# A change to a kernel

A Trainium2 kernel in raw Bass. Each change is traced through the code before it is run; then its result is given, and at the end why.

## The inputs

From the reference program:

~~~python
D_MODEL = 1024
BATCH = 1
SEQ = 256
DEPTH = 2
N_A_LAYERS = DEPTH // 2
N_B_LAYERS = DEPTH - N_A_LAYERS
RMS_EPS = 1e-6
GATED_NORM_EPS = 1e-5
SSM_EXPAND = 2
SSM_D_INNER = SSM_EXPAND * D_MODEL
SSM_HEAD_DIM = 64
SSM_N_HEADS = SSM_D_INNER // SSM_HEAD_DIM
SSM_N_GROUPS = 8
SSM_D_STATE = 128
SSM_CONV = 4
SSM_CHUNK = 128
SSM_CONV_DIM = SSM_D_INNER + 2 * SSM_N_GROUPS * SSM_D_STATE
SSM_IN_DIM = SSM_D_INNER + SSM_CONV_DIM + SSM_N_HEADS
ATT_PATTERNS = ((128, 1), (512, 4), (2048, 16))
ATT_N_GROUPS = len(ATT_PATTERNS)
ATT_HEAD_DIM = 128
ATT_HEADS_PER_GROUP = 8
ATT_KV_HEADS_PER_GROUP = 2
ATT_Q_DIM = ATT_N_GROUPS * ATT_HEADS_PER_GROUP * ATT_HEAD_DIM
ATT_KV_DIM = ATT_N_GROUPS * ATT_KV_HEADS_PER_GROUP * ATT_HEAD_DIM
ATT_OUT_DIM = ATT_HEADS_PER_GROUP * ATT_HEAD_DIM
ROPE_DIM = ATT_HEAD_DIM // 4
ROPE_THETA = 500000.0
FFN_DIM = 2816
FFN_CONV = 3
CHUNK = 64
RET_HEADS = 4
RET_QK_DIM = 256
RET_V_DIM = 512
RET_QK_W = RET_HEADS * RET_QK_DIM
def setup_inputs(seed=0):
    out = dict(first_inputs(seed))
    for name, value in second_inputs(seed + 1).items():
        if name != "x":
            out[name + "_2"] = value
    return out
def setup_inputs(seed=0):
    import zlib
    import numpy as np
    out = dict(_drawn_inputs(seed))
    spreads = {}
    factors = {'ssm_conv_b': 2.733,
     'ssm_d': 5.885,
     'ssm_norm': 3.941,
     'kv_norm': 8.0,
     'b_norm': 8.0,
     'ffn_norm': 3.376,
     'b_gate_2': 8.0,
     'ret_gn_g_2': 6.129,
     'conv_ln_g_2': 5.001,
     'conv_ln_b_2': 5.593,
     'b_conv_out_2': 3.33,
     'norm_xattn_g_2': 8.0,
     'norm_mem_g_2': 8.0,
     'norm_ffn_g_2': 2.776,
     'ffn_dw_b_2': 4.089,
     'norm_final_g_2': 2.842}
    for name, (base, spread) in spreads.items():
        noise = np.random.default_rng([zlib.crc32(name.encode()), seed]).standard_normal(out[name].shape)
        drawn = base * np.exp(spread * noise) if base else spread * noise
        out[name] = __import__('jax').numpy.asarray(drawn.astype(out[name].dtype))
    for name, factor in factors.items():
        out[name] = (out[name] * factor).astype(out[name].dtype)
    return out
~~~

## The kernel

This version passes the check below. Parts that the changes do not touch are left out, as marked.

~~~python
from contextlib import ExitStack, contextmanager
import numpy as np
import concourse.bass as bass
import concourse.mybir as mybir
F32 = mybir.dt.float32
F32R = mybir.dt.float32r
I32 = mybir.dt.int32
ACT = mybir.ActivationFunctionType
ALU = mybir.AluOpType
AX_X = mybir.AxisListType.X
P = 128
T = 256
TT = T // P
D = 1024
DC = D // P
SSM_IN = 2048
SSM_C = SSM_IN // P
HEADS_S, HEAD_S = 32, 64
# ... lines 19 to 26 left out
ROPE = 32
ROPE_PAIRS = ATT_G * (ATT_KV + ATT_H) // 2
RH, RQK, RV = 4, 256, 512
RCHUNK = 64
CTAPS = 31
XH, XHD = 4, 256
LAYERS2 = 2
NORM_PIECES = 4
NEG = -1.0e30
ROUND = 1.5 * 2.0 ** 23
TURN_PARTS = (6.28125, 2029.0 / 2 ** 20, float(np.float32(2 * np.pi - 6.28125 - 2029.0 / 2 ** 20)))
HALF_TURN = float(np.nextafter(np.float32(np.pi), np.float32(0)))
WIDE = 2048
NARROW = (FC // 2) * P
RAW = 5
HI = 3
# ... lines 43 to 49 stand in the diff
    s += [("up_a", "feat", DC, FC, 0), ("down", "pair", FC // 2, 16, DC)]
    s += [("att_k", "feat", DC, 3, 0), ("att_v", "tok", DC, 3, DC), ("att_q", "feat", DC, 12, 2 * DC)]
    s += [("att_o", "feat", DC, 4, 0)]
    s += [("up_a", "feat", DC, FC, 0), ("down", "pair", FC // 2, 16, DC)]
    for _ in range(LAYERS2):
        s += [("glu", "feat", DC, 8, MIXER_AT), ("ret_q", "feat", DC, 4, MIXER_AT), ("ret_k", "feat", DC, 4, MIXER_AT),
              ("ret_v", "tok_pair", DC // 2, 8, MIXER_AT), ("ret_g", "feat", DC, 8, MIXER_AT),
              ("gates", "feat", DC, 8, MIXER_AT), ("ret_out", "deep", 16, 8, RET_AT), ("mem_k", "feat", DC, 4, MEM_AT), ("conv_out", "feat", DC, 4, CONV_AT),
              ("mix", "feat", DC, 4, MIX_AT)]
        s += [("mem_q", "feat", DC, 4, XN_AT), ("mem_v", "tok_pair", DC // 2, 4, MEM_AT), ("mem_o", "feat", DC, 4, HEADS_AT)]
        s += [("up_b", "feat", DC, FC, 0), ("down", "pair", FC // 2, 16, DC)]
    return s
class Seg:
    def __init__(self, name, kind, nk, units, chunk0, base, at):
        self.name, self.kind, self.nk, self.units, self.chunk0 = name, kind, nk, units, chunk0
        self.base, self.at = base, at
        self.size = NARROW if kind == "pair" else WIDE
def plan():
    segs, base, rows = [], 0, {WIDE: 0, NARROW: 0}
    for name, kind, nk, units, chunk0 in segments():
        s = Seg(name, kind, nk, units, chunk0, base, 0)
# ... lines 71 to 78 left out
        n, first = 0, s.base + s.peel
# ... lines 80 to 100 left out
class Engine:
# ... lines 102 to 110 left out
    def passed(self, sem, n):
        self.seen[sem] = self.seen.get(sem, 0) + n
# ... lines 113 to 119 left out
        before = dict(self.seen)
# ... lines 121 to 128 left out
    def sweep(self, seg, body, steps=None):
        for u in range(seg.peel):
            body(u, u)
        first = seg.peel
# ... lines 133 to 139 left out
def build(nc, dram):
# ... lines 141 to 143 left out
    elsewhere = (base_of("att_o")[0] + 2,)
    col, ncol = column_names()
    with ExitStack() as ctx:
# ... lines 147 to 158 left out
        in_hi, in_lo = in_both[:, :, 0], in_both[:, :, 1]
# ... lines 160 to 170 left out
        ARENA = 14400
# ... lines 172 to 182 left out
        xn = view(ARENA - 2048, DC, T)
# ... lines 184 to 247 left out
        acc_free = sem("acc_free")
# ... lines 249 to 263 left out
        inh_ready = sem("inh_ready")
        in_ready = sem("in_ready")
# ... lines 266 to 342 left out
        def walk():
# ... lines 344 to 349 left out
            take.next = lambda: left[0]
            return take
        n = NORM_PIECES
        pieces = [("norm", n), ("groups", GROUPS_S), ("norm", n), ("hid", FC)]
        pieces += [("norms", 2 * n), ("heads", ATT_H), ("norm", n), ("hid", FC)]
        pieces += LAYERS2 * [("norm", n), ("ret", 8), ("memory", n), ("conv", 2), ("mix", 4), ("xheads", XH),
                             ("norm", n), ("hid", FC)]
        piece, made, count = {}, {}, {"all": 0, "vector": 0, "pool": 0}
        for name, n in pieces:
            maker = "pool" if name in ("groups", "hid", "ret", "mix") else "vector"
            piece.setdefault(name, []).append(count["all"])
            made.setdefault(name, []).append(count[maker])
            count["all"] += n
# ... lines 363 to 369 stand in the diff
        def weights(g):
            return w_hi[g % HI], w_lo[g % RAW]
        def banks_of(g):
            return [acc[g % 4][:, m * T:(m + 1) * T] for m in range(2)]
        def scaled_units(nth):
            return EARLY * (nth + 1 - (nth > 4) - (nth > 7))
        def unit_bank(seg, j):
            return acc[(seg.base + j) % (2 if seg.name == "att_q" else 4)]
        def slots(first, n):
            at = first % IN_CHUNKS
            return slice(at, at + n)
        def wide_banks(g):
            first = g - g % 2
# ... lines 383 to 389 left out
        def stages(*first_stack, second):
            for stage in first_stack:
                stage()
            for l in range(LAYERS2):
                for stage in second(l):
                    stage()
# ... lines 396 to 402 left out
        def _(sp):
# ... lines 404 to 421 left out
            def rows(g):
# ... lines 423 to 430 left out
                for half in range(2):
                    sp.dma_start(e_off[g % 3][half * HEAD_S:(half + 1) * HEAD_S].rearrange("p (c l) -> p c l", c=2),
                                 src[1:2].rearrange("a (c k l) -> a k c l", c=2, k=2)[:, half].broadcast_to([HEAD_S, 2, P])
# ... lines 434 to 455 left out
            for s in segs:
# ... lines 457 to 460 left out
                if s.name == "up_a" and layer == 0 and s.base < 50:
# ... lines 462 to 471 left out
        def _(pe):
# ... lines 473 to 475 left out
            def parts(name, nth, n, each, low, per=1, first=0):
                high, made_low = piece[name][nth] + first, made[name][nth] + first
                return [(range(each * p, each * (p + 1)), high + per * (p + 1), low, made_low + per * (p + 1)) for p in range(n)]
            def units(name, second_half=None, after=None, needs=None, bank=None, within=None, early=None, early_at=0, stats=None, wide_tail=False):
# ... lines 480 to 484 left out
                def body(u, j):
# ... lines 486 to 498 left out
                    elif seg.name in ("up_a", "up_b") and j >= TWO_FROM:
# ... lines 500 to 503 left out
                    if seg.name == "att_q" and j >= 2:
# ... lines 505 to 507 left out
                    def product(m, k, w, moving, start=False, stop=False):
                        first = early_at if early is not None and j < EARLY else seg.chunk0
# ... lines 510 to 516 left out
                    if seg.name in ("up_a", "up_b") and TWO_FROM <= j < TWO_TO:
                        banks = two_banks(seg, j)
                        def both_inputs(m, ks):
                            for k in ks:
                                ins = mm(banks[m][:], hi[:, k, m * P:(m + 1) * P], in_both[:, seg.chunk0 + k].rearrange("p a l -> p (a l)"),
# ... lines 522 to 525 left out
                        for m in range(2):
                            for k in range(nk):
                                mm(banks[m][:, 0:T], lo[:, k, m * P:(m + 1) * P], in_hi[:, seg.chunk0 + k, :], start=False, stop=False)
                        for m in range(2):
                            last = both_inputs(m, range(1, nk))
                    elif side_by_side(seg.name, j, seg.units):
                        begins, ends = not (pair and j % 2), not pair or j % 2 == 1
                        def both_parts(ks):
                            for k in ks:
                                first = seg.chunk0 - (22 if seg.name == "ssm_out" and k >= 14 else 0)
# ... lines 536 to 543 left out
                        for k in range(nk):
                            if pair and j % 2 and k == nk - 3:
                                pe.wait_ge(gin_ready, second_half)
                            last = product(0, k, lo, in_hi)
                        if ends:
                            last = both_parts(range(1 if begins else 0, nk))
                    elif early == -1 and j == 0:
                        for m in range(tiles):
                            for k in range(nk):
# ... lines 553 to 561 left out
                                product(m, k, hi, in_hi, start=k == 0)
                            for k in range(nk):
                                if m == 0:
                                    pe.wait_ge(early_lo, k + 1)
                                product(m, k, hi, in_lo)
                            for k in range(nk):
# ... lines 568 to 571 left out
                                last = product(m, k, lo, in_hi, stop=k == nk - 1)
                    elif early is not None and j < EARLY:
                        for m in range(tiles):
                            for k in range(nk):
                                if j == 0 and m == 0:
                                    pe.wait_ge(early_hi, DC * (early + 1) + k + 1)
                                product(m, k, hi, in_hi, start=k == 0)
                                product(m, k, lo, in_hi)
                            for k in range(nk):
                                if j == 0 and m == 0:
                                    pe.wait_ge(early_lo, DC * (early + 1) + k + 1)
                                last = product(m, k, hi, in_lo, stop=k == nk - 1)
# ... lines 584 to 588 left out
                            if j == EARLY - 1 and m == 0 and early == -1:
                                pe.wait_ge(ssm_in, 16 * 3)
                                pe.wait_ge(val_ready, NORM_PIECES)
                                dt_products(0)
                    elif needs and j == (0 if early is None else EARLY):
                        for m in range(tiles):
                            for chunks, high, _, _ in needs:
                                if m == 0:
                                    pe.wait_ge(inh_ready, high)
                                for k in chunks:
                                    product(m, k, hi, in_hi, start=k == 0)
                                    product(m, k, lo, in_hi)
                            for chunks, _, low_sem, low in needs:
                                if m == 0:
                                    pe.wait_ge(low_sem, low)
                                for k in chunks:
                                    last = product(m, k, hi, in_lo, stop=k == nk - 1)
                    else:
                        for m in range(tiles):
                            for k in range(nk):
                                if pair and j % 2 and k == nk - 3:
                                    pe.wait_ge(gin_ready, second_half)
                                product(m, k, hi, in_hi, start=k == 0 and not (halves and j % 2))
                                product(m, k, hi, in_lo)
                                last = product(m, k, lo, in_hi, stop=k == nk - 1 and not (halves and j % 2 == 0))
# ... lines 614 to 618 left out
                def groups(u, pieces):
# ... lines 620 to 625 left out
                    for ready, signal in ((0, 1), (2, 3)):
                        for piece_of in pieces:
                            pe.wait_ge(inh_ready if ready == 0 else piece_of[2], piece_of[signal])
                            for k in piece_of[0]:
                                c = seg.chunk0 + k - (22 if k >= 14 else 0)
                                out = acc[g % 4][:, 0:T]
                                if ready == 0:
                                    mm(out, hi[:, k, :], in_hi[:, c, :], start=k == 0, stop=False)
                                    mm(out, lo[:, k, :], in_hi[:, c, :], start=False, stop=False)
                                else:
                                    last = mm(out, hi[:, k, :], in_lo[:, c, :], start=False, stop=k == nk - 1)
# ... lines 637 to 639 left out
            def some_chunks(seg, u, ks, back, high, low, low_sem=in_ready):
# ... lines 641 to 644 left out
                    pe.wait_ge(acc_free, g - back)
                hi, lo = (w[:].rearrange("p (k n) -> p k n", k=DC) for w in weights(g))
                pe.wait_ge(inh_ready, high)
                pe.wait_ge(low_sem, low)
                for m in range(2):
                    out, at = acc[g % 4][:, m * T:(m + 1) * T], slice(m * P, (m + 1) * P)
                    for k in ks:
                        c = seg.chunk0 + k
                        mm(out, hi[:, k, at], in_hi[:, c, :], start=k == 0 and m == 0, stop=False)
                        mm(out, hi[:, k, at], in_lo[:, c, :], start=False, stop=False)
                        last = mm(out, lo[:, k, at], in_hi[:, c, :], start=False, stop=k == DC - 1 and m == 1)
                if ks[-1] == DC - 1:
                    last.then_inc(unit_done, 1)
# ... lines 658 to 664 stand in the diff
                E.wait(sum_ready, 1 + DC)
                mm(pA[:, 0:T], ones[:], ssum, start=True, stop=True).then_inc(ssum_ready, 1)
            def two_norm_stats():
                E.wait(sum_ready, 1 + DC)
                pe.wait_ge(twice_ready, 1)
                mm(pA[:, T:2 * T], ones[:], ssum2, start=True, stop=True)
                mm(pA[:, 0:T], ones[:], ssum, start=True, stop=True).then_inc(ssum_ready, 1)
            def ssd_first(g):
                pe.wait_ge(silu_ready, 2 * g + 2)
                if g:
                    pe.wait_ge(m_v, g)
                    pe.wait_ge(copy_a, g)
                for t in range(TT):
# ... lines 678 to 684 left out
            def ssd_second(g):
# ... lines 686 to 690 left out
                for t in range(TT):
                    for h in range(4):
                        c, half = h // 2, h % 2 * HEAD_S
                        last = mm(pC[half:half + HEAD_S, (2 * c + t) * P:(2 * c + t + 1) * P], xdt[:, t, h, :],
# ... lines 695 to 719 left out
            def dt_products(t):
                for k in range(DC):
                    last = mm(pB[:, t * HEADS_S:(t + 1) * HEADS_S], xn[:, k, t * P:(t + 1) * P], w_dt[:, k, :],
# ... lines 723 to 727 left out
            def mamba():
# ... lines 729 to 762 left out
                E.passed(in_ready, NORM_PIECES)
                project("xbc", after=first_half, needs=parts("norm", 0, NORM_PIECES, DC // NORM_PIECES, in_ready),
                        early=-1, early_at=DC)
                E.passed(silu_ready, 16)
                project("z", after=second_half, within=within_second)
                early_groups = parts("groups", 0, 4, 2, gin_ready)
                late_groups = parts("groups", 0, GROUPS_S, 2, gin_ready)[4:7] + [
                    (range(14, 16), piece["groups"][0] + GROUPS_S, group_low, 1)]
# ... lines 771 to 778 left out
                E.passed(gin_ready, GROUPS_S - 1)
                E.passed(y_ready, GROUPS_S)
# ... lines 781 to 784 left out
            def ffn(name, nth, early):
                def run():
                    E.passed(in_ready, NORM_PIECES)
                    project(name, needs=parts("norm", nth, NORM_PIECES, DC // NORM_PIECES, in_ready),
                            early=early, early_at=LATE_AT, stats=norm_stats, wide_tail=early > 0)
                    E.wait(gin_ready, FC // 2)
                    E.passed(gin_ready, FC // 2)
                    project("down", E.seen[gin_ready], after=memory_stats if early == 0 else None)
                return run
# ... lines 794 to 808 left out
            def att_turn(h):
                pe.wait_ge(pn_v, 2 * h + 2)
                if h:
                    pe.wait_ge(pt_a, 3 * h)
                    if h >= 2 or h % 2 == 0:
                        pe.wait_ge(in_ready, made["heads"][0] + (h if h == 7 else h - h % 2))
# ... lines 815 to 820 left out
            def att_out(h, beside):
                pe.wait_ge(pt_a, 3 * h + (4 if beside else 3))
                if h:
                    pe.wait_ge(in_ready, made["heads"][0] + h)
# ... lines 825 to 831 left out
            def attention():
                E.passed(in_ready, NORM_PIECES)
                project("att_k", early=1, stats=norm_stats)
                project("att_v", needs=parts("norms", 0, NORM_PIECES, DC // NORM_PIECES, in_ready))
                E.passed(in_ready, NORM_PIECES)
                def heads(u, j):
                    if j in turns_at:
                        att_turn(turns_at[j])
                    if j in scores_at:
                        att_scores(scores_at[j])
                    if j in outs_at:
                        att_out(outs_at[j], j in turns_at)
                project("att_q", after=heads, needs=parts("norms", 0, NORM_PIECES, DC // NORM_PIECES, in_ready, first=NORM_PIECES))
                seg, unit, _ = units("att_o")
                def some(u, ks):
                    some_chunks(seg, u, ks, 1, piece["heads"][0] + ks[-1] + 1, made["heads"][0] + ks[-1] + 1)
                some(0, (0, 1))
                att_scores(6)
                att_out(5, False)
                some(0, (2, 3))
                att_scores(7)
                some(0, (4,))
                att_turn(6)
                some(0, (5,))
                some(1, (0, 1))
                att_out(6, False)
                some(1, (2,))
                att_turn(7)
                some(1, (3,))
                some(0, (6,))
                att_out(7, False)
                some(1, (4, 5))
                some(0, (7,))
                some(1, (6, 7))
                E.passed(in_ready, ATT_H)
                for u in range(2, seg.units):
                    unit(u, u)
# ... lines 869 to 895 left out
            def mixer(l):
                def run():
                    E.passed(in_ready, NORM_PIECES)
                    project("glu", needs=parts("norm", 3 + 2 * l, NORM_PIECES, DC // NORM_PIECES, in_ready),
# ... lines 900 to 927 left out
                    E.wait(in_ready, NORM_PIECES)
                    project("mem_k")
                    E.wait(in_ready, 2)
                    project("conv_out")
                    E.passed(gin_ready, 4)
                    seg, unit, _ = units("mix")
                    def some(u, ks):
                        n = ks[-1] // 2 + 1
                        some_chunks(seg, u, ks, 3, piece["mix"][l] + n, made["mix"][l] + n, gin_ready)
# ... lines 937 to 961 left out
            def x_out(l, h):
# ... lines 963 to 966 left out
                if h >= 2:
                    pe.wait_ge(in_ready, made["xheads"][l] + h - 1)
# ... lines 969 to 974 left out
            def cross(l):
                def run():
# ... lines 977 to 992 left out
                    def some(u, ks):
                        some_chunks(seg, u, ks, 3, piece["xheads"][l] + ks[-1] // 2 + 1, made["xheads"][l] + ks[-1] // 2 + 1)
# ... lines 995 to 1001 left out
                    E.passed(in_ready, XH)
# ... lines 1003 to 1005 left out
            ffn_b = lambda l: ffn("up_b", 4 + 2 * l, 5 + 3 * l)
            stages(mamba, ffn("up_a", 1, 0), attention, ffn("up_a", 2, 2), second=lambda l: (mixer(l), cross(l), ffn_b(l)))
# ... lines 1008 to 1017 left out
        def _(dve):
# ... lines 1019 to 1022 left out
            def split(u, seg, j):
# ... lines 1024 to 1028 left out
                tt(w_lo[g % RAW][:, 0:n], raw[g % RAW][:, 0:n], w_hi[g % HI][:, 0:n], ALU.subtract).then_inc(lo_ready, 1)
# ... lines 1030 to 1088 left out
            def residual(name, nth=None, gain=None, at=0, twice=False, beside=None, final=False):
# ... lines 1090 to 1097 left out
                def early_parts(c, n):
                    for m in range(n):
                        ts(in_hi[:, bass.ds(c + (at + m), 1), :], x[:, bass.ds(c + m, 1), :], column(c, m), None, ALU.mult
                           ).then_inc(early_hi, 1)
                    for m in range(n):
                        dve.wait_ge(early_hi, c + (DC * (nth + 1) + m + 1))
                        stt(out=in_lo[:, bass.ds(c + (at + m), 1), :], in0=x[:, bass.ds(c + m, 1), :], scalar=column(c, m),
                            in1=in_hi[:, bass.ds(c + (at + m), 1), :], op0=ALU.mult, op1=ALU.subtract).then_inc(early_lo, 1)
# ... lines 1106 to 1176 left out
                E.passed(sum_ready, 1 + DC)
# ... lines 1178 to 1180 left out
            def residual_pairs(name, nth, gain, at):
# ... lines 1182 to 1191 left out
                def low(u):
                    for c in (2 * u, 2 * u + 1):
                        dve.wait_ge(early_hi, DC * (nth + 1) + c + 1)
                        stt(out=in_lo[:, at + c, :], in0=x[:, c, :], scalar=wcol(gain, c), in1=in_hi[:, at + c, :],
                            op0=ALU.mult, op1=ALU.subtract).then_inc(early_lo, 1)
# ... lines 1197 to 1216 left out
                for c in (6, 7):
                    ts(in_hi[:, at + c, :], x[:, c, :], wcol(gain, c), None, ALU.mult).then_inc(early_hi, 1)
# ... lines 1219 to 1221 left out
                E.passed(sum_ready, 1 + DC)
# ... lines 1223 to 1229 left out
                E.settle()
            def scaled(name, src, r, out, signal, chunks=range(DC)):
                for c in chunks:
                    column = two_gain[:, c:c + 1] if name is None else wcol(name, c)
                    ins = stt(out=out[:, c, :], in0=src[:, c, :], scalar=column, in1=r[:], op0=ALU.mult, op1=ALU.mult)
                    if c % (DC // NORM_PIECES) == DC // NORM_PIECES - 1:
                        ins.then_inc(signal, 1)
                    else:
                        E.mark(ins)
            def low_parts(src, chunk0, pieces, each, first=0):
                for n in range(first, pieces):
                    E.wait(inh_ready)
                    cs_ = slots(chunk0 + n * each, each)
# ... lines 1243 to 1257 stand in the diff
                banks = banks_of(u)
                for late in range(1, SSM_TAPS):
                    for m in range(2):
                        w = wcol("ssm_conv_w", chunks[m] * SSM_TAPS + SSM_TAPS - 1 - late)
                        if late > 1:
                            E.settle(1)
                        o = cv[u % 3][:, m, late:T]
                        ins = stt(out=o, in0=banks[m][:, 0:T - late], scalar=w, in1=o, op0=ALU.mult, op1=ALU.add)
                        E.mark(ins) if late < SSM_TAPS - 1 or m == 0 else ins.then_inc(acc_free, 1)
            def dt_first():
                dve.wait_ge(ssm_in, 16 * 3)
                dve.wait_ge(dt_mm, 1)
                tt(dt_raw, pB[:, 0:64].rearrange("p (t h) -> p t h", t=TT), dtb.unsqueeze(1).broadcast_to([P, TT, HEADS_S]),
                   ALU.add).then_inc(dt_v, 1)
            def dt_second():
# ... lines 1273 to 1278 left out
                E.mark(tt(dt_fix, dt_exp, dt_fix, ALU.subtract))
# ... lines 1280 to 1342 left out
            def mamba():
                nc.vector.memset(ones[:], 1.0).then_inc(ones_in, 1)
                dve.wait_ge(cols_in, 16)
                def first_split(half):
                    at = slice(half * WIDE // 2, (half + 1) * WIDE // 2)
                    if half == 0:
# ... lines 1349 to 1351 left out
                    tt(w_lo[0][:, at], raw[0][:, at], w_hi[0][:, at], ALU.subtract).then_inc(lo_ready if half else half_lo, 1)
                for i in range(DC // 2):
                    dve.wait_ge(x_in[i], 16)
                    for c in (2 * i, 2 * i + 1):
                        ts(in_hi[:, DC + c, :], x[:, c, :], wcol("a_norm", c), None, ALU.mult).then_inc(early_hi, 1)
                    for c in (2 * i, 2 * i + 1):
                        dve.wait_ge(early_hi, c + 1)
                        stt(out=in_lo[:, DC + c, :], in0=x[:, c, :], scalar=wcol("a_norm", c), in1=in_hi[:, DC + c, :],
                            op0=ALU.mult, op1=ALU.subtract).then_inc(early_lo, 1)
# ... lines 1361 to 1369 left out
                scaled("a_norm", x, rstd, xn, val_ready)
                scale_unit(xbc_seg, -1, 0)
                low_parts(xn, 0, NORM_PIECES // 2, DC // NORM_PIECES)
                scale_unit(xbc_seg, -1, 1)
                low_parts(xn, 0, NORM_PIECES, DC // NORM_PIECES, first=NORM_PIECES // 2)
# ... lines 1375 to 1413 left out
                E.passed(silu_ready, 16 + GROUPS_S)
# ... lines 1415 to 1443 left out
                dve.wait_ge(inh_ready, piece["groups"][0] + GROUPS_S)
                tt(in_lo[:, 0:2, :], xbc[:, 14:16, :], in_hi[:, 0:2, :], ALU.subtract).then_inc(group_low, 1)
                E.passed(inh_ready, GROUPS_S)
# ... lines 1447 to 1457 left out
            def ffn_a(layer):
                def run():
                    nth = 2 * layer
                    norm(f"ffn_norm{layer}", nth)
                    hid0 = made["hid"][layer]
                    conv, seg = f"ffn_conv{layer}", take("up_a")
# ... lines 1464 to 1478 left out
                    def halves_added(u):
                        banks, f, n = two_banks(seg, u), f_a[:, u % 2], (TWO_TO - TWO_FROM) * layer + u - TWO_FROM
# ... lines 1481 to 1484 left out
                    def later_taps(u):
                        n = (TWO_TO - TWO_FROM) * layer + u - TWO_FROM
# ... lines 1487 to 1496 left out
                    for u in range(TWO_FROM):
# ... lines 1498 to 1500 left out
                        if u in casts_ahead:
                            split(casts_ahead[u], seg, casts_ahead[u])
                    for u in range(TWO_FROM, TWO_TO):
# ... lines 1504 to 1506 left out
                    for u in range(TWO_TO, seg.units):
                        split(u + 2, seg, u + 2)
                        first(u)
                    E.passed(silu_ready, FC)
                    E.passed(inh_ready, FC)
# ... lines 1512 to 1519 left out
            def ffn_b(l):
                def run():
                    norm(f"f_norm{l}", 5 + 3 * l)
# ... lines 1523 to 1541 left out
                    def halves_added(u):
                        banks, f = two_banks(seg, u), f_b[:, u % 2]
                        for m in range(2):
                            dve.wait_ge(side_b, 2 * ((TWO_TO - TWO_FROM) * l + u - TWO_FROM) + m + 1)
                            ins = tt(f[:, m, :], f[:, m, :], banks[m][:, 0:T], ALU.add)
                            E.mark(ins) if m == 0 else ins.then_inc(acc_free, 1)
                    for u in range(TWO_FROM):
# ... lines 1549 to 1551 left out
                        if u in casts_ahead:
                            split(casts_ahead[u], seg, casts_ahead[u])
                        second(u)
                    split(TWO_FROM + 2, seg, TWO_FROM + 2)
                    for u in range(TWO_FROM, TWO_TO):
# ... lines 1557 to 1559 left out
                        E.passed(silu_ready, 1)
                        split(u + 3, seg, u + 3)
                    for u in range(TWO_TO, seg.units):
# ... lines 1563 to 1566 left out
                    E.passed(inh_ready, FC)
# ... lines 1568 to 1589 left out
            def att_low(h):
                dve.wait_ge(inh_ready, piece["heads"][0] + h + 1)
                tt(in_lo[:, h, :], turn_z[:, 0:T], in_hi[:, h, :], ALU.subtract).then_inc(in_ready, 1)
# ... lines 1593 to 1600 left out
            def attention():
                norm("kv_norm", 1, DC)
                project("att_k", nth=1)
                dve.wait_ge(tab_in, 16)
                def queries(u, j, banks):
                    if j == 0:
                        dve.wait_ge(in_ready, made["norms"][0] + NORM_PIECES)
                        scaled("b_norm", x, rstd, xn, val_ready)
                    if j == 1:
                        low_parts(xn, 2 * DC, NORM_PIECES, DC // NORM_PIECES)
# ... lines 1611 to 1613 left out
                project("att_v", None, queries)
                seg = take("att_q")
# ... lines 1616 to 1641 left out
                split(2, take.next(), 2)
                att_low(6)
                att_low(7)
                E.passed(inh_ready, ATT_H)
                nc.vector.tensor_copy(small[:, 8:9], tables[:, 640:641]).then_inc(tab_free, 1)
                residual_pairs("att_o", 2, "ffn_norm1", LATE_AT)
# ... lines 1648 to 1671 left out
            def rotary(u, j, banks):
# ... lines 1673 to 1681 left out
                E.mark(tt(qk[:, bass.ds(u, 1), o, :], rt[:, 0:1, :], rt[:, 3:4, :], ALU.subtract))
# ... lines 1683 to 1726 left out
            def mixer(l):
                def run():
                    norm(f"mix_norm{l}" if l else None, 3 + 3 * l, MIXER_AT)
# ... lines 1730 to 1770 left out
                    E.passed(inh_ready, 8)
                    def conv_end(u, j, banks):
# ... lines 1773 to 1787 left out
                        if j == 5:
                            low_parts(mem_t, MEM_AT, NORM_PIECES, DC // NORM_PIECES)
# ... lines 1790 to 1795 left out
                    def normed(u, j, banks):
                        if j in (1, 2):
                            low_parts(cvo[:, 4 * j - 4:], CONV_AT + 4 * j - 4, 1, 4)
# ... lines 1799 to 1811 left out
                    E.passed(inh_ready, 4)
# ... lines 1813 to 1831 left out
            def x_low(l, h):
                dve.wait_ge(inh_ready, piece["xheads"][l] + h + 1)
                at = HEADS_AT + 2 * h
                tt(in_lo[:, at:at + 2, :], (pD, pB)[h % 2][:].rearrange("p (c l) -> p c l", c=2), in_hi[:, at:at + 2, :], ALU.subtract
                   ).then_inc(in_ready, 1)
            def cross(l):
                def run():
# ... lines 1839 to 1861 left out
                    E.passed(inh_ready, XH)
# ... lines 1863 to 1872 left out
            stages(mamba, ffn_a(0), attention, ffn_a(1), second=lambda l: (mixer(l), cross(l), ffn_b(l)))
            finish()
        @block.scalar
        def _(act):
# ... lines 1877 to 1925 left out
            def high_parts(src, chunk0, pieces, each, ready=None):
                for n in range(pieces):
                    if ready is not None:
                        E.wait(ready)
                    copy(in_hi[:, slots(chunk0 + n * each, each), :], src[:, n * each:(n + 1) * each, :]
                         ).then_inc(inh_ready, 1)
            def norm(chunk0=0, roots=norm_root):
                seg = take.next()
# ... lines 1934 to 1936 left out
                high_parts(xn, chunk0, NORM_PIECES, DC // NORM_PIECES, val_ready)
# ... lines 1938 to 1942 left out
            def residual(name, nth, gain, at):
                seg = take(name)
                def high(u):
                    act.wait_ge(acc_free, seg.base + u + 1)
                    for c in (2 * u, 2 * u + 1):
                        fn(in_hi[:, at + c, :], x[:, c, :], ACT.Copy, scale=wcol(gain, c)).then_inc(early_hi, 1)
# ... lines 1949 to 2016 left out
            def group_high(g):
                act.wait_ge(scaled_v, g + 1)
                at = DC + 2 * g if g < 7 else 0
                copy(in_hi[:, at:at + 2, :], xbc[:, 2 * g:2 * g + 2, :]).then_inc(inh_ready, 1)
            def mamba():
# ... lines 2022 to 2035 left out
                high_parts(xn, 0, NORM_PIECES, DC // NORM_PIECES, val_ready)
# ... lines 2037 to 2054 left out
                def tap(u):
# ... lines 2056 to 2058 left out
                    if u == 2:
                        act.wait_ge(in_ready, NORM_PIECES)
# ... lines 2061 to 2142 left out
                E.passed(y_ready, GROUPS_S)
                act.wait_ge(rest_in, 32)
                project("ssm_out")
            def hidden(ready):
                def use(u, j, banks):
# ... lines 2148 to 2151 left out
                    copy(in_hi[:, bass.ds(u + DC, 1), :], f_h[:, r, :].unsqueeze(1)).then_inc(inh_ready, 1)
                return use
            def ffn_a(layer):
                def run():
                    norm()
                    seg, conv = take("up_a"), f"ffn_conv{layer}"
                    def silu(u):
                        E.wait(conv_ready)
                        fn(f_s[:, u % 2, :], f_g[:, u % 2, :], ACT.Silu).then_inc(silu_ready, 1)
                    def high(u):
                        E.wait(hid_ready)
                        copy(in_hi[:, u + DC, :], f_h[:, u % 2, :]).then_inc(inh_ready, 1)
                    def side(u):
                        act.wait_ge(unit_done, seg.base + u + 1)
                        for m in range(2):
                            copy(f_a[:, u % 2, m, :], two_banks(seg, u)[m][:, T:2 * T]).then_inc(side_f, 1)
                    def last_taps(u):
                        n = (TWO_TO - TWO_FROM) * layer + u - TWO_FROM
                        act.wait_ge(gate_sum, n + 1)
# ... lines 2171 to 2178 stand in the diff
                            high(u)
                    split(TWO_FROM + 2, seg, TWO_FROM + 2)
                    for u in range(TWO_FROM, TWO_TO):
                        side(u)
                        last_taps(u)
                        silu(u - 1)
                        split(u + 3, seg, u + 3)
                        high(u - 1)
                    silu(TWO_TO - 1)
                    high(TWO_TO - 1)
                    for u in range(TWO_TO, seg.units):
                        if u < seg.units - 1:
                            split(u + 3, seg, u + 3)
# ... lines 2192 to 2202 left out
            def ffn_b(l):
                def run():
                    norm()
                    seg = take("up_b")
                    def silu(u):
                        E.wait(conv_ready)
                        fn(f_s[:, u % 2, :], f_g[:, u % 2, :], ACT.Silu).then_inc(silu_ready, 1)
                    def high(u):
                        copy(in_hi[:, u + DC, :], f_h[:, u % 2, :]).then_inc(inh_ready, 1)
                    def used(u):
                        silu(u)
                        act.wait_ge(acc_free, seg.base + u + 1)
                        high(u)
                    def side(u):
# ... lines 2217 to 2226 stand in the diff
                    for u in range(TWO_FROM, TWO_TO):
                        side(u)
                        split(u + 3, seg, u + 3)
                        if u > TWO_FROM:
                            E.wait(hid_ready)
                        else:
                            act.wait_ge(acc_free, seg.base + u)
                        high(u - 1)
                        silu(u)
                    E.wait(hid_ready)
                    high(TWO_TO - 1)
                    for u in range(TWO_TO, seg.units):
                        if u < seg.units - 1:
# ... lines 2240 to 2257 left out
            def att_high(h):
                act.wait_ge(o_mm, h + 1)
                copy(in_hi[:, h, :], turn_z[:, 0:T]).then_inc(inh_ready, 1)
# ... lines 2261 to 2271 left out
            def attention():
                norm(DC)
                project("att_k", lambda u, j, banks: rope_out(u, acc[(segs[5].base + u) % 4], 1.0), nth=1)
                v_copy = copy_out(tokens_of(v_tok))
                def values(u, j, banks):
                    v_copy(u, j, banks)
                    if j == 1:
                        high_parts(xn, 2 * DC, NORM_PIECES, DC // NORM_PIECES, val_ready)
                project("att_v", values, steps={a_order: 1})
                seg = take("att_q")
# ... lines 2282 to 2302 left out
                split(2, take.next(), 2)
# ... lines 2304 to 2318 left out
                residual("att_o", 2, "ffn_norm1", LATE_AT)
# ... lines 2320 to 2366 left out
            def ret_high(l, u):
                act.wait_ge(gated_v, 8 * l + u + 1)
                copy(in_hi[:, 2 * u + RET_AT:2 * u + RET_AT + 2, :], ret_y[:, 2 * u:2 * u + 2, :]).then_inc(inh_ready, 1)
            def mixer(l):
                def run():
                    norm(MIXER_AT, norm_root if l else two_roots)
# ... lines 2373 to 2398 left out
                    def conv_stats(u, j, banks):
# ... lines 2400 to 2402 left out
                        if j == 3:
                            high_parts(mem_t, MEM_AT, NORM_PIECES, DC // NORM_PIECES, val_ready)
# ... lines 2405 to 2412 left out
                    def conv_branch(u, j, banks):
# ... lines 2414 to 2417 left out
                        E.wait(lnn_v, NORM_PIECES // 2)
# ... lines 2419 to 2423 left out
                    def mixed(u, j, banks):
                        E.wait(val_ready)
                        copy(in_hi[:, bass.ds(u * 2 + MIX_AT, 2), :], gate[:, bass.ds(u * 2 + DC, 2), :]).then_inc(inh_ready, 1)
# ... lines 2427 to 2441 left out
            def x_high(l, h):
                act.wait_ge(xo_mm, XH * l + h + 1)
                at = HEADS_AT + 2 * h
                copy(in_hi[:, at:at + 2, :], (pD, pB)[h % 2][:].rearrange("p (c l) -> p c l", c=2)).then_inc(inh_ready, 1)
# ... lines 2446 to 2479 left out
            stages(mamba, ffn_a(0), attention, ffn_a(1), second=lambda l: (mixer(l), cross(l), ffn_b(l)))
# ... lines 2481 to 2484 left out
        def _(pool):
            E = Engine(pool, p_order)
            take = walk()
            tt, ts, stt = nc.gpsimd.tensor_tensor, nc.gpsimd.tensor_scalar, nc.gpsimd.scalar_tensor_tensor
            def skip(*names):
                for n in names:
                    take(n)
            def low_parts(name, first_piece, dst, src, before=None):
                seg = take(name)
                def body(u, j):
                    if before:
                        before(u, j)
                    pool.wait_ge(inh_ready, u + (first_piece + 1))
# ... lines 2498 to 2503 stand in the diff
                    pool.wait_ge(silu_ready, u + (gates + 1))
                    if TWO_FROM <= u < TWO_TO:
                        pool.wait_ge(val_taps, (TWO_TO - TWO_FROM) * n + u - TWO_FROM + 1)
                    else:
                        pool.wait_ge(acc_free, u + (seg_base + 1))
                    pool.wait_ge(gin_ready, u + (made["hid"][n] - 1))
                    tt(f_h[:, j % 2, :], f_s[:, j % 2, :], f_v[:, j % 2, :], ALU.mult).then_inc(hid_ready, 1)
                def multiply_sum(u, j):
                    if not TWO_FROM <= u < TWO_TO:
                        return
                    pool.wait_ge(silu_ready, 16 + GROUPS_S + n * FC + 8 * (n - 1) + u + 1)
                    pool.wait_ge(acc_free, u + (seg.base + 1))
                    pool.wait_ge(gin_ready, u + (made["hid"][n] - 1))
                    tt(f_h[:, j % 2, :], f_s[:, j % 2, :], f_b[:, j % 2, 0, :], ALU.mult).then_inc(hid_ready, 1)
# ... lines 2518 to 2523 stand in the diff
                seg = None
# ... lines 2525 to 2530 stand in the diff
                    low_parts("conv_out", piece["mix"][l], lambda u: bass.ds(u * 2 + MIX_AT, 2),
                              lambda u, j: gate[:, bass.ds(u * 2 + DC, 2), :])
                    skip("mix")
                return run
            def ssd_mask(g):
                pool.wait_ge(rows_in[g % 2], 32 * (g // 2 + 1))
                seg = seg_m[g % 2].rearrange("p t h l -> p (t h) l")
                tt(seg, seg, tri_mask.unsqueeze(1).broadcast_to([P, TT * 4, P]), ALU.add).then_inc(seg_v, 1)
            def mamba():
                for g in range(GROUPS_S):
                    ssd_mask(g)
                for g in range(GROUPS_S - 1):
                    pool.wait_ge(inh_ready, piece["groups"][0] + g + 1)
# ... lines 2544 to 2550 stand in the diff
    k, n = w.shape
    v = w.reshape(k // P, P, n // P, P)
    if order is not None:
        v = v[:, :, order]
    nk, per = (8, 2) if k == D else ((16, 1) if k == 16 * P else (FC // 2, 1))
    if k == FFN:
        v = v.reshape(2, nk, P, n // P, P).transpose(3, 0, 2, 1, 4)
        return v.reshape(-1, P, nk * P)
    v = v.reshape(nk, P, n // P // per, per, P).transpose(2, 1, 0, 3, 4)
    return v.reshape(-1, P, nk * per * P)
def wide_tiles(w):
    k, n = w.shape
# ... lines 2563 to 2566 left out
def constants():
# ... lines 2568 to 2572 left out
    half = ROPE // 2
# ... lines 2574 to 2579 left out
    for first, sign in ((0, f(-1)), (ROPE, f(1))):
        t1[first:first + half, 0:T] = np.cos(ang)
        t1[first:first + half, T:2 * T] = sign * np.sin(ang)
# ... lines 2583 to 2599 left out
def arrays(v):
# ... lines 2601 to 2610 left out
    half = ROPE // 2
    dims = np.concatenate([np.arange(half), np.arange(ROPE, ROPE + half), np.arange(half, ROPE), np.arange(ROPE + half, HD)])
# ... lines 2613 to 2664 left out
~~~

## The check

Each version is built for the chip and then run in the instruction-level simulator with its race detector on. The run must end, and the outputs must be finite and agree with the reference within bounds. A version can fail by a data race, a semaphore race, a deadlock, NaN or inf, wrong values, a read of memory that it has not written, or a refusal by the build. The simulator fills memory that was never written with NaN and refuses most reads of bytes that still belong to an earlier tile. The race detector takes semaphore waits and drains, with what follows from them, as order. Queue order serves between TensorE's matmuls and transposes, except in the row-tile case below; on another engine it does not order a compute instruction's write after an earlier compute instruction's read, whatever the distance. It also counts as data races, when nothing orders them, two engines on one PSUM bank and 32-partition quadrant, reads included; two matmuls from different row tiles of one tiling mode into one bank and quadrant; and two Pool instructions in which different Q7 cores both read or both write the same 16 partitions, the cores being counted from each operand's start partition. A wait on an engine's compute instruction covers its earlier compute instructions. Most reads of SBUF or PSUM bytes last written under another tensor's name are refused, padding included.

## Change 1, to the kernel above

~~~diff
--- before.py
+++ after.py
@@ -43,7 +43,7 @@
 IN_CHUNKS = DC + FC
 CONV_AT, MIX_AT, MEM_AT, XN_AT, HEADS_AT, RET_AT, MIXER_AT, LATE_AT = 0, DC, 22, 0, DC, 6, 22, 22
 EARLY = 3
-TWO_FROM, TWO_TO = 8, 19
+TWO_FROM, TWO_TO = 6, 21
 WARM = 20, 8, 2, 5
 def segments():
     s = [("xbc", "feat", DC, 16, 0), ("z", "feat", DC, 8, 0), ("ssm_out", "deep", SSM_C, 8, DC)]
@@ -363,7 +363,7 @@
             count[maker] += n - (name == "groups")
         def side_by_side(name, j, units):
             return name == "down" and j < units - 2 or name == "ssm_out" and 2 <= j < units - 1 or name == "ret_out"
-        casts_ahead = {0: 4, 1: 5, 2: 6, 4: 7, 5: 8, 7: 9}
+        casts_ahead = {0: 4, 1: 5, 2: 6, 4: 7}
         def two_banks(seg, u):
             pair = (seg.base + TWO_FROM - 1) % 4 // 2 ^ 1 ^ (u - TWO_FROM) % 2
             return acc[2 * pair], acc[2 * pair + 1]
@@ -658,7 +658,7 @@
             def project(name, second_half=None, after=None, needs=None, **early):
                 seg, body, _ = units(name, second_half, after, needs, **early)
                 if seg.kind == "pair":
-                    pe.wait_ge(acc_free, seg.base - 2)
+                    pe.wait_ge(acc_free, seg.base - 1)
                 E.sweep(seg, body)
                 return seg
             def norm_stats():
@@ -1243,15 +1243,14 @@
                     tt(in_lo[:, cs_, :], src[:, n * each:(n + 1) * each, :], in_hi[:, cs_, :], ALU.subtract
                        ).then_inc(in_ready, 1)
             def norm(name, nth, chunk0=0):
-                seg, half = take.next(), NORM_PIECES // 2
+                seg = take.next()
                 split(2, seg, 2)
                 reciprocal_std(rstd[:])
                 scaled(name, x, rstd, xn, val_ready)
                 scale_unit(seg, nth, 0)
-                low_parts(xn, chunk0, half, DC // NORM_PIECES)
                 scale_unit(seg, nth, 1)
                 split(3, seg, 3)
-                low_parts(xn, chunk0, NORM_PIECES, DC // NORM_PIECES, first=half)
+                E.passed(inh_ready, NORM_PIECES)
             def conv4(u):
                 chunks = conv_chunks(u)
                 dve.wait_ge(tap_a, u + 1)
@@ -2171,8 +2170,8 @@
                         fn(f_g[:, u % 2, :], f_a[:, u % 2, 0], ACT.Copy, scale=wcol(conv, u * FFN_TAPS + 2)).then_inc(tap_f, 1)
                         act.wait_ge(acc_free, seg.base + u + 1)
                         fn(f_v[:, u % 2, :], f_a[:, u % 2, 1], ACT.Copy, scale=wcol(conv, u * FFN_TAPS + (FC * FFN_TAPS + 2))).then_inc(tap_f, 1)
-                    done = (0, 1, 2, 3, 4, 5, 7)
-                    for n in range(6):
+                    done = (0, 1, 2, 3, 5)
+                    for n in range(4):
                         split(n + 4, seg, n + 4)
                         for u in range(done[n], done[n + 1]):
                             silu(u)
@@ -2217,10 +2216,10 @@
                         act.wait_ge(unit_done, seg.base + u + 1)
                         for m in range(2):
                             copy(f_b[:, u % 2, m, :], two_banks(seg, u)[m][:, T:2 * T]).then_inc(side_b, 1)
-                    done = (0, 1, 2, 4, 5, 7)
-                    for n in range(6):
+                    done = (0, 1, 2, 4, 5)
+                    for n in range(4):
                         split(n + 4, seg, n + 4)
-                        for u in range(done[n], done[n + 1] if n < 5 else done[n]):
+                        for u in range(done[n], done[n + 1]):
                             used(u)
                     silu(TWO_FROM - 1)
                     split(TWO_FROM + 2, seg, TWO_FROM + 2)
@@ -2498,6 +2497,12 @@
                     d = dst(u)
                     tt(in_lo[:, d, :], src(u, j), in_hi[:, d, :], ALU.subtract).then_inc(gin_ready, 1)
                 E.sweep(seg, body)
+            def norm_low_parts(first_piece, chunk0):
+                each = DC // NORM_PIECES
+                for n in range(NORM_PIECES):
+                    pool.wait_ge(inh_ready, first_piece + n + 1)
+                    d = slots(chunk0 + n * each, each)
+                    tt(in_lo[:, d, :], xn[:, n * each:(n + 1) * each, :], in_hi[:, d, :], ALU.subtract).then_inc(in_ready, 1)
             def ffn(name, n):
                 def multiply(u, j):
                     seg_base, gates = seg.base, 16 + GROUPS_S + n * FC
@@ -2518,6 +2523,7 @@
                 def run():
                     nonlocal seg
                     seg = take.next()
+                    norm_low_parts(piece["norm"][n + 1 if name == "up_a" else 2 * n], 0)
                     low_parts(name, piece["hid"][n], lambda u: bass.ds(u + DC, 1), lambda u, j: f_h[:, j % 2].unsqueeze(1),
                               multiply if name == "up_a" else multiply_sum)
                     skip("down")
@@ -2525,6 +2531,7 @@
                 return run
             def mixer(l):
                 def run():
+                    norm_low_parts(piece["norm"][3 + 2 * l], MIXER_AT)
                     skip("glu", "ret_q", "ret_k", "ret_v")
                     low_parts("ret_g", piece["ret"][l], lambda u: bass.ds(u * 2 + RET_AT, 2), lambda u, j: ret_y[:, bass.ds(u * 2, 2), :])
                     skip("gates", "ret_out", "mem_k")
@@ -2544,7 +2551,10 @@
                     d = slice(DC + 2 * g, DC + 2 * g + 2)
                     tt(in_lo[:, d, :], xbc[:, 2 * g:2 * g + 2, :], in_hi[:, d, :], ALU.subtract).then_inc(gin_ready, 1)
                 skip("xbc", "z", "ssm_out")
-            stages(mamba, ffn("up_a", 0), lambda: skip("att_k", "att_v", "att_q", "att_o"),
+            def attention():
+                norm_low_parts(piece["norms"][0], DC)
+                skip("att_k", "att_v", "att_q", "att_o")
+            stages(mamba, ffn("up_a", 0), attention,
                    ffn("up_a", 1), second=lambda l: (mixer(l), lambda: skip("mem_q", "mem_v", "mem_o"),
                                                      ffn("up_b", 2 + l)))
 def tiles(w, order=None):
~~~

### Trace

1. Hunks in order.
 - `TWO_FROM, TWO_TO` goes from 8, 19 to 6, 21. Two-bank units of up_a/up_b become 6..20, which touches `two_banks`, side buffers and counters.
 - `casts_ahead` loses 5:8 and 7:9 (`w_lo` ring).
 - The PE wait before a "pair" segment goes from `seg.base - 2` to `seg.base - 1` (`acc_free`).
 - DVE `norm` drops both `low_parts` calls and adds `E.passed(inh_ready, NORM_PIECES)`.
 - ACT `done` tables are shortened in ffn_a and ffn_b (`w_hi` splits, silu, high).
 - Pool gains `norm_low_parts` (reads `xn` and `in_hi`, writes `in_lo`, increments `in_ready`), called in ffn, mixer and a new attention stage.

2. Weight splits. ACT, `range(4)`, splits 4..7, then `split(TWO_FROM + 2)` is 8, and u = 6..20 with `u + 3` gives 9..23. At u = 21 the `u < seg.units - 1` test fails. The old sequence was 4..9, 10, 11..21, 22, 23: again 4..23, each once. DVE ffn_b does 4..7 from `casts_ahead`, 8, then 9..23; its tail lines are left out. DVE ffn_a prints `split(u + 2)` for the tail, so u = 21 gives 23; if the hidden two-bank loop also uses u + 2, it gives 8..22, fitting the old 10..20.

3. Do the `done` tables skip a unit? In ffn_a, (0,1,2,3,5) handles 0, 1, 2, then 3 and 4. The two-bank loop begins with `silu(u - 1)` = 5 and `high(u - 1)` = 5. In ffn_b, (0,1,2,4,5) handles 0, 1, {2,3}, 4, then `silu(TWO_FROM - 1)` = 5 and `high(5)` at u = 6. Every unit occurs once.

4. Could a split now hang? ACT's split 7 at n = 3 reuses `w_hi[g % 3]` of unit 4, whose low part DVE makes at u = 0 (`casts_ahead` 0:4); beside its weights, PE unit 4's own wait is for an early bank release. ACT's split 8 follows; it needs unit 5's slot, with low part 5 made at u = 1. In ffn_b `silu(5)` precedes it and needs DVE's conv of unit 5, which DVE reaches before its own split 8. No cycle appears.

5. Banks. For base 32: `(32 + 5) % 4 // 2` = 0, so unit 6 takes pair 1 (banks 2, 3), unit 7 pair 0, unit 20 pair 1. Unit 5 sits in bank 1, outside pair 1. Against 8 the start moves by two, so the parity of base + TWO_FROM - 1 is unchanged and only the pair flips. Unit 21 has bank 53 % 4 = 1 in pair 0, last used by two-bank unit 19; formerly unit 19 took bank 3 of pair 1, last used by unit 17. The needed release is g - 1 in both; the branch `j >= TWO_FROM` holds for it, its wait being left out.

6. Does down start too soon? Its base is 54, banks 54 % 4 = 2 and 3, pair 1. Unit 20 held pair 1, so releases through 20 are needed: 32 + 21 = 53 = `seg.base - 1`. Formerly unit 19 (bank 3) was the last one there: 52 = base - 2. The changed constant matches. For up_b at base 202: 207 % 4 = 3, first pair 0, unit 20 pair 0, down at 224 takes banks 0, 1. Again base - 1 is right. Base 92 and 312 behave like 32. Unit 21 in the other pair is what units 20 and 21 were before.

7. Counters tied to the range: `val_taps`, `gate_sum`, `side_b` use `(TWO_TO - TWO_FROM) * layer + u - TWO_FROM`, so 15 units per layer on both producer and consumer sides (`side_b` counts two for each unit). Buffers indexed `u % 2` keep their parity since 6 and 8 are even. Pool's `silu_ready` formula counts FC per ffn and does not depend on the range.

8. Pool indices. `piece["norm"]` has entries 0 mamba, 1 ffn 0, 2 ffn 1, 3 mixer 0, 4 ffn_b 0, 5 mixer 1, 6 ffn_b 1. The calls use n + 1 = 1, 2; 2 * n = 4, 6; 3 + 2l = 3, 5; attention uses `piece["norms"][0]`. All match, and chunk0 values 0, MIXER_AT = 22 and DC equal those of the removed DVE calls. The last mixer slice is 28..29 of 30.

9. Are Pool's reads ordered? ACT's `high_parts` waits `val_ready` for each piece, copies, increments `inh_ready`. Pool waits `first_piece + n + 1`, which orders both ACT's `in_hi` and DVE's `xn`. Operands are SBUF, [P, 2, 256], all starting at partition 0, as `group` low parts are, so each Q7 core stays in its own partitions.

10. Is Pool's write into `in_lo` after PE's older reads? Before the first `val_ready` DVE needs `ssum_ready`, incremented by a matmul behind the previous segment's matmuls on PE; a wait on an engine's compute instruction covers its earlier compute instructions. Thus, for attention, down's reads of chunks 8..29 precede writes to 8..15. The early inputs at 22..29 are disjoint there.

11. `in_ready` now has two producers. Do increments mix? Mamba's DVE 1..4 precede DVE's later `val_ready`, thus Pool's 5..8. In attention Pool gives 9..12, and DVE waits `in_ready >= made["norms"][0] + NORM_PIECES` = 8 + 4 before `scaled("b_norm", ...)`; its own 13..16 follow. That line also protects `xn` from being overwritten under Pool's read. `att_low` follows PE work that consumed those, and Pool's ffn 1 pieces follow through `inh_ready`. Memory and xheads increments come behind PE units that waited for the norm pieces. The totals agree because "norm" still counts as a vector piece on the same semaphore.

12. What left with the removed DVE calls? Four `E.wait(inh_ready)` went, replaced in the count by `E.passed`. DVE is therefore no longer held until ACT has read `xn`. `xn` is the last 2048 columns of the arena; writes there before unit 3 would be exposed, since units 0..2 use early inputs. From unit 3 on, PE's `needs` wait on `in_ready` orders a later writer that waits for those units; in attention DVE's second scaling of `xn` has its own `in_ready` wait. The other arena views are left out, so no overlap can be shown. The next norm's `xn` write is ordered through `in_ready`, PE, `ssum_ready`.

13. Could Pool block? Each new call stands at its stage's beginning and waits only on ACT pieces, which need DVE's `scaled` and PE's stats matmul, none of which depends on later Pool work. DVE's `scale_unit` for 0 and 1 depends on early units that use `early_hi`/`early_lo`.

14. Weighing: no printed line gives a fault. The riskiest new access is Pool's read of `xn` beside DVE's second scaling in attention, closed by `dve.wait_ge(in_ready, made["norms"][0] + NORM_PIECES)`. What remains is an unseen arena overlap with `xn` in early units, which would surface as a race, or a hidden tail line. The forecast is a pass.

Verdict before the run: it passes the check (chance of passing: 77 in 100).

### Result

The version passed the check. It also gave the right result on a Trainium2 chip.

## Why change 1 passed

A near version deadlocked:

~~~text
DeadlockException: Deadlock detected!
simulate(): machine quiescent with 58 timeline(s) still parked — deadlock:
  core 0 I-17660: parked on SemWait { wait: SyncWait { sync_type: semaphore, id: 134, ant_name: Some("in_ready"), wait_mode: sem_ge_imm, wait_value: Some(12), wait_reg: None }, receive_overhead_ns: 7 }
  core 0 I-22320: parked on SemWait { wait: SyncWait { sync_type: semaphore, id: 107, ant_name: Some("unit_done"), wait_mode: sem_ge_imm, wait_value: Some(74), wait_reg: None }, receive_overhead_ns: 8 }
[cut]
~~~

From that version to this one:

~~~diff
--- before.py
+++ after.py
@@ -2498,8 +2498,8 @@
                     tt(in_lo[:, d, :], src(u, j), in_hi[:, d, :], ALU.subtract).then_inc(gin_ready, 1)
                 E.sweep(seg, body)
-            def norm_low_parts(nth, chunk0):
+            def norm_low_parts(first_piece, chunk0):
                 each = DC // NORM_PIECES
                 for n in range(NORM_PIECES):
-                    pool.wait_ge(inh_ready, piece["norm"][nth] + n + 1)
+                    pool.wait_ge(inh_ready, first_piece + n + 1)
                     d = slots(chunk0 + n * each, each)
                     tt(in_lo[:, d, :], xn[:, n * each:(n + 1) * each, :], in_hi[:, d, :], ALU.subtract).then_inc(in_ready, 1)
@@ -2524,5 +2524,5 @@
                     nonlocal seg
                     seg = take.next()
-                    norm_low_parts(n + 1 if name == "up_a" else 2 * n, 0)
+                    norm_low_parts(piece["norm"][n + 1 if name == "up_a" else 2 * n], 0)
                     low_parts(name, piece["hid"][n], lambda u: bass.ds(u + DC, 1), lambda u, j: f_h[:, j % 2].unsqueeze(1),
                               multiply if name == "up_a" else multiply_sum)
@@ -2532,5 +2532,5 @@
             def mixer(l):
                 def run():
-                    norm_low_parts(3 + 2 * l, MIXER_AT)
+                    norm_low_parts(piece["norm"][3 + 2 * l], MIXER_AT)
                     skip("glu", "ret_q", "ret_k", "ret_v")
                     low_parts("ret_g", piece["ret"][l], lambda u: bass.ds(u * 2 + RET_AT, 2), lambda u, j: ret_y[:, bass.ds(u * 2, 2), :])
@@ -2552,5 +2552,8 @@
                     tt(in_lo[:, d, :], xbc[:, 2 * g:2 * g + 2, :], in_hi[:, d, :], ALU.subtract).then_inc(gin_ready, 1)
                 skip("xbc", "z", "ssm_out")
-            stages(mamba, ffn("up_a", 0), lambda: skip("att_k", "att_v", "att_q", "att_o"),
+            def attention():
+                norm_low_parts(piece["norms"][0], DC)
+                skip("att_k", "att_v", "att_q", "att_o")
+            stages(mamba, ffn("up_a", 0), attention,
                    ffn("up_a", 1), second=lambda l: (mixer(l), lambda: skip("mem_q", "mem_v", "mem_o"),
                                                      ffn("up_b", 2 + l)))
~~~

The change takes `low_parts` out of DVE's shared `norm`, which attention also calls as `norm("kv_norm", 1, DC)`. Four increments of `in_ready` therefore leave attention too and need a new maker. Here that is Pool's `norm_low_parts(piece["norms"][0], DC)`, before its skips.

By the code, mamba brings `in_ready` to 4 and ffn 0 to 8, so `made["norms"][0]` is 8. Pool's four pieces give 9 to 12. That meets PE's `needs=parts("norms", 0, ...)` for `att_v` and DVE's `dve.wait_ge(in_ready, made["norms"][0] + NORM_PIECES)`, which is 12.

The near version left attention as `lambda: skip("att_k", "att_v", "att_q", "att_o")`, and its helper indexed only `piece["norm"]`, whereas this norm is entered under "norms". No printed line that could run before those waits raised `in_ready` past 8 there. Its message shows I-17660 parked on `in_ready` at 12, likely DVE's wait, since PE's first low wait would be 9. I-22320 wants `unit_done` at 74: `att_v` has base 73, so that is its first unit, which PE cannot finish without those low parts.

The deciding rule comes from the code: a threshold wait needs enough increments from some engine. The message confirms it.

The trace in hindsight. The forecast was right. Steps 8 and 11 decided it: they match the attention call to `piece["norms"][0]` and count Pool's 9..12 against DVE's wait for 12.

Step 10 is false in "The early inputs at 22..29 are disjoint there": `project("att_k", early=1, stats=norm_stats)` gives no `early_at`, so the default 0 puts them at chunks 0..7. They are still disjoint from Pool's 8..15.

Steps 2, 5 and 12 rested partly on left-out lines: the DVE loops, a bank wait, and the arena views over `xn`. The pass settles these for the simulator's check, and the chip run also gave the right result.

To carry over. When a shared helper loses the increments that several stages wait for, list every caller of the helper and find in each stage the new maker, with its piece index and the semaphore total that its waits need.
